# A change to a kernel

A Trainium2 kernel in raw Bass. Each change is traced through the code before it is run; then its result is given, and at the end why.

## The inputs

From the reference program:

~~~python
D_MODEL = 1024
BATCH = 1
SEQ = 512
DEPTH = 1
GRID_W = 64
CTX_LEN = 256
D_MIX = D_MODEL
RET_DIM = 64
RET_WIDTH = D_MIX // 2
RET_HEADS = RET_WIDTH // RET_DIM
RWKV_DIM = 64
RWKV_WIDTH = D_MIX - RET_WIDTH
RWKV_HEADS = RWKV_WIDTH // RWKV_DIM
DECAY_LORA = 64
ICLR_LORA = 64
GATE_LORA = 128
CHUNK = 128
CONV_W = 3
N_EXPERTS = 16
EC_CAPACITY = 2
D_EXPERT = D_MODEL
ROPE_BASE = 10000.0
NORM_EPS = 1e-6
RWKV_GN_EPS = 64e-5
RET_COLS = 5 * RET_WIDTH
RWKV_SPLITS = (RWKV_WIDTH, RWKV_WIDTH, RWKV_WIDTH, DECAY_LORA, DECAY_LORA, ICLR_LORA, GATE_LORA, GATE_LORA)
RWKV_COLS = sum(RWKV_SPLITS)
D_IN = RET_COLS + RWKV_COLS
DEPTH_2 = 2
N_MIXERS = 3
HEAD_DIM = 64
EPS = 1e-6
NEG_INF = -1e30
A_HEADS = D_MODEL // HEAD_DIM
A_WINDOWS = (128, 512, 2048)
A_DILATIONS = (1, 4, 16)
A_GROUPS = len(A_WINDOWS)
ROPE_THETA = 500000.0
ROPE_DIMS = HEAD_DIM // 4
B_CONV_WIDTH = 3
C_Q_HEADS = D_MODEL // HEAD_DIM
C_KV_HEADS = 4
C_THETA = 10000.0
Q_BLOCK = 128
D_FF = 4 * D_MODEL
def setup_inputs(seed=0):
    out = dict(first_inputs(seed))
    for name, value in second_inputs(seed + 1).items():
        if name != "x":
            out[name + "_2"] = value
    return out
def setup_inputs(seed=0):
    import zlib
    import numpy as np
    out = dict(_drawn_inputs(seed))
    spreads = {}
    factors = {'rwkv_lnx_b': 8.0,
     'norm1_2': 2.787,
     'a_q_gain_2': 8.0,
     'a_k_gain_2': 8.0,
     'norm2_2': 3.792}
    for name, (base, spread) in spreads.items():
        noise = np.random.default_rng([zlib.crc32(name.encode()), seed]).standard_normal(out[name].shape)
        drawn = base * np.exp(spread * noise) if base else spread * noise
        out[name] = __import__('jax').numpy.asarray(drawn.astype(out[name].dtype))
    for name, factor in factors.items():
        out[name] = (out[name] * factor).astype(out[name].dtype)
    return out
~~~

## The kernel

This version passes the check below. Parts that the changes do not touch are left out, as marked.

~~~python
from contextlib import ExitStack
import numpy as np
import concourse.bass as bass
from concourse import mybir
F32 = mybir.dt.float32
F32R = mybir.dt.float32r
U32 = mybir.dt.uint32
ALU = mybir.AluOpType
ACT = mybir.ActivationFunctionType
AX = mybir.AxisListType.X
P = 128
D = 1024
KD = D // P
T = 512
TC = 256
TA = T + TC
NT = T // P
NTC = TC // P
HD = 64
CH = 64
# ... lines 21 to 29 left out
CAP = 2 * T // E_N
FF = 4 * D
GRID_W = 64
SLOTS = 5
PW = 256
ROWS = 2
WIDE = 512
HK = KD // 2
HALO = 64
# ... lines 39 to 41 left out
class Tally:
    def __init__(self, sem):
        self.sem, self.n = sem, 0
# ... lines 45 to 48 left out
    def mark(self, ins):
        self.n += 1
        ins.then_inc(self.sem, 1)
    def settle(self, eng):
        eng.wait_ge(self.sem, self.n)
class Stream:
    def __init__(self, nc, slots, lo, hi, full, used, hi_ready, lo_ready, formed):
        self.nc, self.slots, self.lo, self.hi = nc, slots, lo, hi
        self.full, self.used, self.hi_ready, self.lo_ready, self.formed = full, used, hi_ready, lo_ready, formed
        self.panels, self.landed, self.shape, self.slot, self.before = [], [], [], [], []
        self.items, self.split = [], []
# ... lines 60 to 64 left out
    def add_slots(self, slots, full):
        first = len(self.items)
# ... lines 67 to 70 left out
        return len(self.slots)
    def add_single_slots(self, n, full):
        first = self.add_slots([None] * n, full) - n
        self.holder[first:] = [float("inf")] * n
        return list(range(first, first + n))
    def place(self, pieces, shape, n_slot, ends, slot=None):
        p = len(self.panels)
        s = min(range(n_slot), key=lambda i: self.holder[i]) if slot is None else slot
        self.slot.append(s)
        self.before.append(self.holder[s] if self.counts[s] else -1)
        if self.holder[s] != float("inf"):
            self.holder[s] = ends
        self.counts[s] += 16 * len(pieces)
        self.panels.append(pieces)
# ... lines 85 to 93 stand in the diff
            units = [(self.hi_at + i) % HI_UNITS for i in range(n)]
            self.hi_at = (self.hi_at + n) % HI_UNITS
            item.hi = units[0] * HI_UNIT
            item.hi_before = max(self.hi_holder[i] for i in units)
            for i in units:
                self.hi_holder[i] = len(self.items)
# ... lines 100 to 112 stand in the diff
    def add_matrix(self, w, rows, c0, c1, split=True, n_slot=SLOTS):
        for c in range(c0, c1, PW):
            self.add((w[rows:rows + D, c:min(c + PW, c1)], 0), split=split, n_slot=n_slot)
    def add_wide(self, w, rows, c0, c1):
        for c in range(c0, c1, WIDE):
            for r in range(rows, rows + D, D // 2):
                self.add((w[r:r + D // 2, c:c + WIDE], 0), row=WIDE)
    def add_seven(self, w, rows, turn):
        t = len(self.items)
        pair = [self.place(((w[rows:rows + D // 2, c:c + WIDE], 0),), (HK, WIDE, WIDE), SLOTS, end) for c, end in ((0, t + 1), (WIDE, t + 5))]
        part = lambda buf, c, r: self.view(buf(self.slot[pair[c]]), pair[c])[:, r::2]
        raw = lambda c, r: lambda: part(lambda s: self.slots[s], c, r)
        low = lambda c, r: lambda: part(lambda s: self.lo[:, s], c, r)
        own = lambda i: (lambda: self.own[:, i], lambda: self.own_lo[:, i])
# ... lines 127 to 151 stand in the diff
        V.tensor_tensor(t2, b22, t1, ALU.subtract).then_inc(self.formed, 1)
        dve.wait_ge(self.formed, group.n + 3)
        V.tensor_tensor(t4, b21, t2, ALU.subtract).then_inc(self.formed, 1)
    def view(self, buf, p, used=False):
        k, row, w = self.shape[p]
        v = buf[:, 0:k * row].rearrange("p (k n) -> p k n", k=k)
        return v[:, :, 0:w] if used else v
    def hi_view(self, item):
        k, row, w = item.shape
        return self.hi[:, item.hi:item.hi + k * row].rearrange("p (k n) -> p k n", k=k)
    def load_until(self, sp, n):
        while self.loaded < len(self.panels) and self.before[self.loaded] < n and self.slot[self.loaded] in self.open_slots:
# ... lines 164 to 166 left out
            for src, c in self.panels[p]:
                if c is None:
                    sp.dma_start(self.slots[s], src).then_inc(self.full[s], 16)
# ... lines 170 to 174 left out
    def round_next(self, act):
        item = self.items[self.split[self.rounded]]
        w = item.shape[2]
        if item.formed:
            act.wait_ge(self.formed, item.formed)
        else:
            act.wait_ge(self.full[self.slot[item.panel]], self.landed[item.panel])
        if item.hi_before >= 0:
            act.wait_ge(self.used, item.hi_before + 1)
        self.nc.scalar.copy(self.hi_view(item)[:, :, 0:w], item.raw()[:, :, 0:w]).then_inc(self.hi_ready, 1)
        self.rounded += 1
    def round_until(self, act, n):
        while self.rounded < len(self.split) and self.split[self.rounded] < n:
            self.round_next(act)
    def round_behind(self, act, n, stop):
        while self.rounded < len(self.split) and self.split[self.rounded] < stop and self.items[self.split[self.rounded]].hi_before < n:
            self.round_next(act)
    def reduce_until(self, pool, n):
        while self.reduced < len(self.split) and self.split[self.reduced] < n:
            q = self.reduced
            item = self.items[self.split[q]]
            w = item.shape[2]
# ... lines 197 to 204 stand in the diff
        pe.wait_ge(self.full[self.slot[item.panel]], self.landed[item.panel])
        self.taken += 1
        return item.raw()
    def take_split(self, pe):
        item = self.items[self.taken]
        pe.wait_ge(self.lo_ready, item.order + 1)
        self.taken += 1
        return self.hi_view(item), item.lo()
    def take_split_parts(self, pe):
        item = self.items[self.taken]
        self.taken += 1
        def part(b):
            pe.wait_ge((self.hi_ready, self.lo_ready)[b], item.order + 1)
            return item.lo() if b else self.hi_view(item)
# ... lines 219 to 227 left out
def dense_behind(nc, dst, left, right, ready, stop=KD):
# ... lines 229 to 242 left out
def consts():
# ... lines 244 to 248 left out
    row, column = i[:, None] % CH, i[None, 0:CH]
# ... lines 250 to 277 left out
    own = gamma[2 * np.arange(4)[None] + (i // HD)[:, None]]
# ... lines 279 to 321 left out
def front(nc, g, a, h_all):
    sem, st = g.sem, g.stream
# ... lines 324 to 340 left out
    step = Tally(sem("front_steps"))
    rows = param_rows(a)
    g.col = {}
    for n, group in enumerate(rows):
# ... lines 345 to 348 left out
    halves = (slice(0, 2), slice(64, 66))
    n_tile = NT + NTC
    with ExitStack() as tmp, nc.Block() as block:
        sb = lambda n, s: tmp.enter_context(nc.sbuf_tensor(n, s, F32))
        raw = sb("param_rows", [P, 3, P])
# ... lines 354 to 356 left out
        junk, warm = sb("pre_mix_sq", [P, 2, D]), sb("pre_mix_warm", [P, 1])
        xn = sb("pre_mix_xn", [P, n_tile, D])
# ... lines 359 to 371 left out
        def _(pool):
            nc.gpsimd.memset(raw[:], EPS).then_inc(padded, 1)
            nc.gpsimd.memset(g.ones[:], 1.0)
        @block.scalar
        def _(act):
            act.dma_start(g.ident[:], a["c_ident"]).then_inc(loaded[0], 16)
            act.wait_ge(padded, 1)
            for n, group in enumerate(rows):
                at = 0
                for name, k, src in group:
                    if name.endswith("_al"):
                        act.dma_start(raw[at:at + 1, n, 0:64], src.rearrange("(k n) -> k n", k=1)).then_inc(loaded[1], 16)
                    else:
                        act.dma_start(raw[at:at + k, n, :], src.rearrange("(k n) -> k n", n=P)).then_inc(loaded[min(n, 1)], 16)
# ... lines 386 to 393 left out
            for n, x in enumerate(tiles):
# ... lines 395 to 397 left out
                nc.scalar.activation(junk[:, n % 2, :], x, ACT.Square, accum_out=ms[:, n:n + 1]).then_inc(squares, 1)
# ... lines 399 to 403 left out
            for i in range(2 * KD):
# ... lines 405 to 408 left out
                nc.scalar.copy(h_all[:, i % KD, (lat, ctx)[i // KD]], acc[i % 3][:, 0:nt * P]).then_inc(kept_turned, 1)
        @block.tensor
        def _(pe):
            def turn(i):
# ... lines 413 to 421 left out
            nc.tensor.transpose(params[:, 0, :], raw[:, 0, :], g.ident[:]).then_inc(params_turned, 1)
            pe.wait_ge(silu_ready, 1)
            for n in range(n_panel):
# ... lines 425 to 427 left out
                mod_panel(nc, g, part[n % 2], w, halves).then_inc(st.used, 1)
# ... lines 429 to 443 left out
        def _(dve):
# ... lines 445 to 454 left out
            def normed(n):
                dve.wait_ge(rooted, n + 1)
                step.link(dve, V.reciprocal(rs[:, n:n + 1], rt[:, n:n + 1]))
                V.tensor_scalar(xn[:, n, :], tiles[n], rs[:, n:n + 1], None, ALU.mult).then_inc(scaled, 1)
# ... lines 459 to 477 left out
class FrontTail:
    def __init__(self, nc, g, h_all, h_hi, h_lo):
        self.nc, self.g, self.h_all, self.h_hi, self.h_lo = nc, g, h_all, h_hi, h_lo
        self.modulated = g.sem("pre_mix_modulated")
        self.rounded = g.sem("pre_mix_rounded")
# ... lines 483 to 489 left out
    def round(self, act, i):
        k, t, _ = self.tokens(i)
        act.wait_ge(self.modulated, i + 1)
        self.nc.scalar.copy(self.h_hi[:, k, t], self.h_all[:, k, t]).then_inc(self.rounded, 1)
    def reduce(self, dve, i):
        k, t, _ = self.tokens(i)
        dve.wait_ge(self.rounded, i + 1)
        self.nc.vector.tensor_tensor(self.h_lo[:, k, t], self.h_all[:, k, t], self.h_hi[:, k, t].bitcast(F32), ALU.subtract).then_inc(self.reduced, 1)
class TokenNorm:
    def __init__(self, nc, g, tmp, name, x, banks, gain, permuted, out=None, shift=None, hi=None, lo=None, xn=None, junk=None):
        sb = lambda n, s: tmp.enter_context(nc.sbuf_tensor(name + n, s, F32))
        self.nc, self.g, self.x, self.banks, self.gain, self.shift = nc, g, x, banks, gain, shift
        self.out, self.hi, self.lo = out, hi, lo
        self.order = "c (j p) -> c j p" if permuted else "c (p j) -> c j p"
        self.x_ready = g.sem(name + "_x_ready")
        self.squared = g.sem(name + "_squares")
# ... lines 506 to 508 left out
        self.rounded = g.sem(name + "_rounded")
        self.written = g.sem(name + "_written")
        self.odd_written = g.sem(name + "_odd_written") if hi is None else None
        self.step = Tally(g.sem(name + "_steps"))
        self.junk = sb("_sq", [P, 2, D]) if junk is None else junk
        self.xn = sb("_xn", [P, NT, 2, D // 2]) if xn is None else xn
        self.ms, self.rt, self.rs = (sb(n, [P, NT]) for n in ("_ms", "_rt", "_rs"))
    def square(self, act, j):
        act.wait_ge(self.x_ready, j + 1)
        if j >= 2:
            act.wait_ge(self.squared, j - 1)
        self.nc.scalar.activation(self.junk[:, j % 2], self.x[:, j], ACT.Square, accum_out=self.ms[:, j:j + 1]).then_inc(self.squared, 1)
# ... lines 521 to 523 left out
    def scale(self, dve, j):
# ... lines 525 to 527 left out
        halves = self.x[:, j].rearrange("p (c t) -> p c t", c=2)
        self.nc.vector.tensor_scalar(self.xn[:, j], halves, c, None, ALU.mult).then_inc(self.scaled, 1)
    def turn(self, pe, then=None, busy=(0, 0, 0)):
# ... lines 531 to 562 left out
    def lower(self, dve, k):
        src = self.banks[k % len(self.banks)]
        dve.wait_ge(self.rounded, k + 1)
        self.nc.vector.scalar_tensor_tensor(self.lo[:, k], src, self.gain(k), self.hi[:, k].bitcast(F32), ALU.mult, ALU.subtract).then_inc(self.written, 1)
# ... lines 567 to 575 left out
class PostNorm:
    def __init__(self, nc, g, tmp, name, col, y, row, banks):
        sb = lambda n, s: tmp.enter_context(nc.sbuf_tensor(name + n, s, F32))
        self.nc, self.g, self.col, self.y, self.row, self.banks = nc, g, col, y, row, banks
# ... lines 580 to 582 left out
        self.squared = g.sem(name + "_squares")
# ... lines 584 to 586 left out
        self.step = Tally(g.sem(name + "_steps"))
        self.diag = sb("_diag", [P, KD, P])
        self.junk = sb("_sq", [P, 2, 512])
# ... lines 590 to 609 left out
    def square(self, act, j, c, acc):
        n = self.ahead(j, c)
        if n >= 2:
            act.wait_ge(self.squared, n - 1)
        self.nc.scalar.activation(self.junk[:, n % 2], acc, ACT.Square, accum_out=self.ms[:, j, c:c + 1]).then_inc(self.squared, 1)
# ... lines 615 to 626 left out
    def add(self, dve, j, x, x_ready):
        c = self.rs[:, j:j + 1]
        dve.wait_ge(self.rooted, j + 1)
        self.step.link(dve, self.nc.vector.reciprocal(c, self.rt[:, j:j + 1]))
        dve.wait_ge(self.taken, self.ahead(j, 1) + 1)
        halves = x[:, j].rearrange("p (c t) -> p c t", c=2)
        self.nc.vector.scalar_tensor_tensor(halves, self.y[:, j], c, halves, ALU.mult, ALU.add).then_inc(x_ready, 1)
def retention_inputs(nc, g, tail, hT, q_tok, k_tok, v_tok, gates, rope, loads):
    sem, st = g.sem, g.stream
# ... lines 636 to 641 left out
    step = Tally(sem("ret_rope_steps"))
    with ExitStack() as tmp, nc.Block() as block:
# ... lines 644 to 654 left out
        def _(pe):
            def first(r):
# ... lines 657 to 743 left out
def retention_states(nc, g, q_tok, k_tok, v_tok, qT, kT, S, fade, hop):
    sem = g.sem
# ... lines 746 to 749 left out
    step = Tally(sem("ret_state_steps"))
    n_chunk = NTC + NT
    jobs = [(x, hp) for hp in range(4) for x in "qk"]
    with ExitStack() as tmp, nc.Block() as block:
# ... lines 754 to 757 left out
        def _(pe):
            def turn(n):
# ... lines 760 to 818 left out
def retention(nc, g, tmp, qT, kT, v_tok, gates, S, near, reach, latT):
    sem, p0 = g.sem, g.stream.taken
# ... lines 821 to 824 left out
    squared = sem("ret_squared")
# ... lines 826 to 830 left out
    step = Tally(sem("ret_norm_steps"))
# ... lines 832 to 842 left out
    by_half = lambda x: x.rearrange("p (b i t) -> p b i t", b=2, i=2)
# ... lines 844 to 906 left out
        V = nc.vector
# ... lines 908 to 962 left out
def conv(nc, dve, step, g, idx, out, parts, n=P):
    w = [x[0:n] for x in conv_taps(g, idx)]
    for src, t0, ln in parts:
        step.mark(nc.vector.tensor_scalar(out[0:n, t0:t0 + ln], src[0:n], w[1], None, ALU.mult))
    step.settle(dve)
    for src, t0, ln in parts:
# ... lines 969 to 971 left out
    for src, t0, ln in parts:
# ... lines 973 to 976 left out
    sem, st = g.sem, g.stream
    p0 = st.taken
    lat, ctx = slice(TC, TA), slice(0, TC)
    step = Tally(sem("rw_conv_steps"))
# ... lines 981 to 984 left out
    banks = [(5, 0, 1, 2), (3, 4, 5, 0), (1, 2, 3, 4), (5, 0, 1, 2)]
# ... lines 986 to 1102 left out
class RwkvPrep:
    def __init__(self, nc, g, hp, f, low, par, restart, temps, banks):
        nm = f"rw{hp}_"
        self.nc, self.g, self.hp, self.f, self.low, self.par, self.restart = nc, g, hp, f, low, par, restart
        self.banks = banks
# ... lines 1108 to 1121 left out
        self.step = Tally(g.sem(nm + "prep_steps"))
# ... lines 1123 to 1159 left out
        dst = (self.sg + (self.ic,))[i]
# ... lines 1161 to 1193 left out
        V = self.nc.vector
# ... lines 1195 to 1197 left out
        V = self.nc.vector
# ... lines 1199 to 1203 left out
        V, sg, (e0, e1, e2) = self.nc.vector, self.sg[d], self.ex[d]
# ... lines 1205 to 1215 left out
        V, f = self.nc.vector, self.f
# ... lines 1217 to 1221 left out
        V = self.nc.vector
# ... lines 1223 to 1230 left out
        V, f, (e0, e1, e2) = self.nc.vector, self.f, self.ex[d]
# ... lines 1232 to 1236 left out
    def carries(self, dve, d):
        V, f = self.nc.vector, self.f
        NB = TA // CH
        dve.wait_ge(self.exps_out, 4 * d + 1)
        self.step.link(dve, V.tensor_tensor(f.pe[:, d], f.pc[:, d], f.pn[:, d], ALU.mult))
        for s0, s1, n0 in ((0, NB - 1, 1),) if d == 0 else ((1, NBC, 0), (NBC + 1, NB, NBC), (0, 1, NB - 1)):
# ... lines 1243 to 1245 left out
class RwkvOut:
    def __init__(self, nc, g, hp, f, low, par, latT, banks):
        nm = f"rwo{hp}_"
        self.nc, self.g, self.hp, self.f, self.low, self.par, self.latT, self.banks = nc, g, hp, f, low, par, latT, banks
# ... lines 1250 to 1253 left out
        self.squared = g.sem(nm + "squared")
# ... lines 1255 to 1259 left out
        self.step = Tally(g.sem(nm + "steps"))
# ... lines 1261 to 1297 left out
    def finish(self, dve, i):
        V, step, d = self.nc.vector, self.step, i // 3
# ... lines 1300 to 1307 left out
        if i % 3 == 0:
            dve.wait_ge(self.rooted, d + 1)
            ins = V.scalar_tensor_tensor(y, y, self.col("lnx_w"), self.sq[:, d], ALU.mult, ALU.mult)
        elif i % 3 == 1:
            ins = V.scalar_tensor_tensor(y, y, self.col("lnx_b"), self.f.bonus, ALU.add, ALU.add)
        else:
            dve.wait_ge(self.gated, d + 1)
            ins = V.tensor_tensor(y, y, self.banks[2][d][:], ALU.mult)
# ... lines 1316 to 1318 left out
        nm = f"rwm{hp}_"
# ... lines 1320 to 1324 left out
        self.step = Tally(g.sem(nm + "steps"))
        self.halves = (slice(0, 2), slice(64, 66))
        self.part = part[0:98, 0:self.n_panel * HD].rearrange("r (n c) -> r n c", n=self.n_panel)
        self.turn = [b[:, 0:2 * self.n_panel].rearrange("p (n c) -> p n c", c=2) for b in banks]
# ... lines 1329 to 1349 left out
    def add(self, dve):
        V, g, hp, step = self.nc.vector, self.g, self.hp, self.step
        dve.wait_ge(self.turned, 1)
        c0 = (2 + hp) * KD
        for ins in mod_add(self.nc, g, c0, self.turn):
            step.mark(ins)
        step.settle(dve)
        gains = lambda i: g.cols[:, g.col["gains"] + i * KD:g.col["gains"] + (i + 1) * KD]
        if hp == 2:
            step.link(dve, V.tensor_scalar(g.ffn_scale[:], g.mod[:, c0:c0 + KD, :], 1.0, None, ALU.add))
            step.mark(V.tensor_tensor(g.ffn_scale[:], g.ffn_scale[:], gains(2).unsqueeze(2).to_broadcast([P, KD, 2]), ALU.mult))
        elif hp in (0, 3):
            step.mark(V.tensor_tensor(g.post[:, hp // 3], g.mod[:, c0:c0 + KD, 0], gains(1 + 2 * (hp // 3)), ALU.mult))
def rwkv_scan(nc, g, hp, f, tri, prep_of, out_of, spare, mixed):
    sem = g.sem
    nm = f"rws{hp}_"
    NB, NL = TA // CH, T // CH
# ... lines 1367 to 1375 left out
    step = Tally(sem(nm + "steps"))
# ... lines 1377 to 1382 left out
    with ExitStack() as tmp, nc.Block() as block:
# ... lines 1384 to 1400 left out
        both = [carve(2 * NB) for _ in range(2)]
# ... lines 1402 to 1405 left out
        T1, At, S = AK, AK, E1
        E = [E0, E1]
        bank = [tmp.enter_context(nc.psum_tensor(f"{nm}q{r}", [P, 2, T], F32)) for r in range(3)]
# ... lines 1409 to 1411 left out
        st, p0 = g.stream, g.stream.taken
# ... lines 1413 to 1426 left out
        own = lambda h, s: (h, s)
# ... lines 1428 to 1436 left out
        def four_tiles(lo=0, hi=NB):
# ... lines 1438 to 1448 left out
        def _(pe):
# ... lines 1450 to 1452 left out
            def crossing(d, name, outs, h, s, w=CH):
                row = outs(h, s)[0]
# ... lines 1455 to 1460 left out
            def half_product(name, d, x, xs, y, outs):
                for h, s in four_tiles(0, NB // 2):
                    row, i = xs(h, s + NB // 2 * int(name[1]))
# ... lines 1464 to 1647 left out
        def _(dve):
# ... lines 1649 to 1651 left out
            def run(name, d):
# ... lines 1653 to 1690 left out
                elif name[0] == "S":
                    n = int(name[1:])
                    s, s1 = order[d][n], order[d][n + 1]
# ... lines 1694 to 1726 left out
        def _(act):
# ... lines 1728 to 1747 left out
            for job in act_jobs[1:]:
# ... lines 1749 to 1758 left out
                elif mixed and job == "T2":
                    st.round_until(act, p0 + mods.n_panel + 1)
                    x, hi, lo = mixed
# ... lines 1762 to 1776 left out
        def _(pool):
# ... lines 1778 to 1788 left out
            if mixed:
                st.reduce_until(pool, p0 + mods.n_panel + 1)
                x, hi, lo = mixed
# ... lines 1792 to 1801 left out
    st = g.stream
# ... lines 1803 to 1836 left out
def project_rows(nc, g, name, part, x, norm_of, banks, begun=False, x_after=None, xn=None, junk=None):
    st = g.stream
    first = 1 if begun else 0
# ... lines 1840 to 1845 left out
        norm = norm_of(tmp, [b[:] for b in banks], xn=xn, junk=junk)
# ... lines 1847 to 1896 left out
def project_mixed(nc, g, name, xT, part, x, x_loads, loads, post_of, norm_of, acc, w_r, fold, rows_bank, logit):
    st = g.stream
# ... lines 1899 to 1901 left out
    rounded = g.sem(name + "_rounded")
# ... lines 1903 to 1905 left out
    with ExitStack() as tmp, nc.Block() as block:
        norm = norm_of(tmp, acc[0:4])
# ... lines 1908 to 1914 left out
        halves = [slice(0, T // 2), slice(T // 2, T)]
# ... lines 1916 to 2002 left out
def router(nc, g, h2T, bank, logits, spare, count_up, xq, raw, h2, sel, aff, aff_parts, late_slots):
    sem, st = g.sem, g.stream
# ... lines 2005 to 2021 left out
    step = Tally(sem("router_steps"))
    rounds = CAP // 8
    with ExitStack() as tmp, nc.Block() as block:
        sb = lambda n, s, dt=F32: tmp.enter_context(nc.sbuf_tensor("router_" + n, s, dt))
# ... lines 2026 to 2145 left out
    for first, units in ((0, (("down", 2), ("gate", 4))), (2, (("gate", 5), ("up", 5))), (4, (("gate", 7), ("up", 7)))):
# ... lines 2147 to 2152 left out
def experts(nc, g, xq, xn, ye, selT, h2, sel, aff_parts, gu, hid, aff_col, spare_slots):
    sem, st = g.sem, g.stream
# ... lines 2155 to 2160 left out
    hidden = sem("moe_hidden_ready")
    rounded = sem("moe_down_rounded")
# ... lines 2163 to 2170 left out
    with ExitStack() as tmp, nc.Block() as block:
        acc = {kind: [tmp.enter_context(nc.psum_tensor(f"moe_{kind}{h}", [P, 512], F32)) for h in range(2)] for kind in ("gate", "up")}
        turn = [tmp.enter_context(nc.psum_tensor(f"moe_t{i}", [P, 512], F32)) for i in range(2)]
# ... lines 2174 to 2186 left out
        def _(pe):
            last_turned, u = -1, 0
            def early(t, i):
                nonlocal u
                for kind, n in steps[t][i]:
# ... lines 2192 to 2196 left out
                    if kind in ("second", "half"):
                        slots = slice(4 * CAP, 8 * CAP) if kind == "second" else slice(8 * CAP, 16 * CAP)
# ... lines 2199 to 2288 left out
        def _(dve):
            V = nc.vector
            def hide(q):
# ... lines 2292 to 2296 left out
            def keep(t):
                u = int(counts[t])
                for kind, n in [x for chunk in steps[t] for x in chunk]:
# ... lines 2300 to 2321 left out
                    else:
                        dve.wait_ge(step_kept, u - 7)
                        ins = V.tensor_tensor(xn[:, n], xn[:, n], bank, ALU.add)
# ... lines 2325 to 2347 left out
    st = g.stream
# ... lines 2349 to 2351 left out
        norm = norm_of(tmp, [b[:] for b in banks])
# ... lines 2353 to 2406 left out
PER_GROUP = 6 * NT
# ... lines 2408 to 2419 left out
def dilated(nc, g, f, groups, acc, spill, tables, restore, moves, num, md, o_tok, o_hi, o_lo, others, ahead):
    sem, st = g.sem, g.stream
# ... lines 2422 to 2444 left out
    step = Tally(sem("a_steps"))
# ... lines 2446 to 2456 left out
    with ExitStack() as tmp, nc.Block() as block:
# ... lines 2458 to 2486 left out
        def _(pe):
# ... lines 2488 to 2534 left out
            def score(u):
# ... lines 2536 to 2541 left out
                for i, j in enumerate(tiles(u)):
                    first = j * P if near else HALO + j * P
                    if not near:
                        pieces = [(j, j + 1)]
                    else:
                        pieces = [(j - 1, j + 1)] if j else [(NT - 1, NT), (0, 1)]
# ... lines 2548 to 2555 left out
            def turn(u, e):
# ... lines 2557 to 2628 left out
        def _(act):
            def empty(m):
# ... lines 2631 to 2645 left out
                if part % 3 < 2:
# ... lines 2647 to 2652 left out
                    nc.scalar.activation(groups[n].sq[:, j], flat(acc[j][:]), ACT.Square).then_inc(sq_written, 1)
                nc.scalar.copy((f.q, f.k, groups[n].v)[part % 3][:, j, :], flat(acc[j][:])).then_inc(emptied, 1)
# ... lines 2655 to 2657 left out
            def write_q(n, hp):
# ... lines 2659 to 2661 left out
                nc.scalar.copy(f.qT[:, hp, HALO:HALO + T], flat(tp[:])).then_inc(q_written, 1)
# ... lines 2663 to 2670 left out
            def copy(u, e):
                n = 2 * u + e
                act.wait_ge(turned, n + 1)
                if n >= 2:
                    act.wait_ge(applied, n - 1)
                nc.scalar.copy(f.pT[e][:], tp[:]).then_inc(copied, 1)
# ... lines 2677 to 2679 left out
            def round_out(half, c):
                act.wait_ge(o_turned, 4 * half + c + 1)
                nc.scalar.copy(o_hi[half][:, c], flat((sc[c % 2] if half else tp)[:])).then_inc(o_rounded, 1)
# ... lines 2683 to 2722 left out
        def _(dve):
# ... lines 2724 to 2727 left out
            def maxima(u, e):
# ... lines 2729 to 2739 left out
                V.tensor_reduce(groups[n].md[:, js[0]:js[-1] + 1, 0, h], x, AX, ALU.max, negate=True).then_inc(maxed, 1)
            by_pair = lambda x: x.rearrange("p j e d -> p e j d")
            def keep(n, hp):
                dve.wait_ge(applied, 2 * (group_units[n][(hp + 1) * len(group_units[n]) // 4 - 1] + 1))
                V.tensor_copy(by_pair(groups[n].num[:, :, 2 * hp:2 * hp + 2, :]), pv[:]).then_inc(kept, 1)
# ... lines 2745 to 2774 left out
            def rotate(i, h=slice(0, GH)):
# ... lines 2776 to 2785 left out
                V.tensor_tensor(x1, prod[0], prod[1], ALU.subtract).then_inc(normed, 1)
                V.tensor_tensor(x2, prod[2], prod[3], ALU.add).then_inc(normed, 1)
                dve.wait_ge(normed, 2 * (i + 1) + (2 if h.start else 0))
            def first_shift():
# ... lines 2790 to 2794 left out
                V.tensor_tensor(wt[:], every(top[:], 3), low, ALU.subtract).then_inc(shifted, 1)
# ... lines 2796 to 2809 left out
            def pair_shift():
# ... lines 2811 to 2814 left out
                V.tensor_tensor(wt[:, 0:2], every(top[:], 2), low[:, 0:2], ALU.subtract).then_inc(shifted, 1)
# ... lines 2816 to 2825 left out
            def last_shift(i):
# ... lines 2827 to 2830 left out
                V.tensor_tensor(wd[:, 1, :, h], wt[:, 0, :, h], low[:, 2, :, h], ALU.subtract).then_inc(shifted, 1)
# ... lines 2832 to 2851 left out
            def reduce_out(half, c):
                dve.wait_ge(o_rounded, 4 * half + c + 1)
                V.tensor_tensor(o_lo[half][:, c], flat((sc[c % 2] if half else tp)[:]), o_hi[half][:, c].bitcast(F32),
                                ALU.subtract).then_inc(o_lowered, 1)
# ... lines 2856 to 2914 left out
def norm_slots(i):
    first = PER_GROUP * (i // 2) + 8 * (i % 2 + 1)
    return (first, first + 1, first + 2) if i == 2 * N_GROUP - 1 else (first, first + 2, first + 4)
N_UP = FF // PW
N_DOWN = N_UP // 2
SEVEN = ((0, 0, 0, 0), (1, 1, 0, 0), (4, 0, 0, 1), (3, 1, 1, 1), (5, 0, 1, 1), (6, 1, 0, 1), (2, 0, 1, 0))
FRESH = (0, 1, 3)
def mlp_order():
    order = [("up", 0), ("up", 1)]
    for n in range(N_DOWN):
        order += [("up", u) for u in (2 * n + 2, 2 * n + 3) if u < N_UP] + [("down", n)]
    return order
def mlp(nc, g, nm, yT, x, banks, ahead, groups, norm_of=None, store=None):
    sem, st = g.sem, g.stream
    p0 = st.taken
    order = mlp_order()
    at = [p0 + int(n) for n in np.cumsum([0] + [1 if kind == "up" else len(SEVEN) for kind, _ in order])]
    stop = at[-1] + (1 if norm_of else 0)
# ... lines 2933 to 2954 stand in the diff
            st.load_until(sp, at[-1])
            if store:
                for j in range(NT):
                    sp.wait_ge(added, j + 1)
                    sp.dma_start(store[1][:, j], x[:, j]).then_inc(store[0], 16)
                sp.wait_ge(store[0], 16 * NT)
        @block.tensor
        def _(pe):
            for kind, n in order:
# ... lines 2964 to 2970 stand in the diff
                            dense_behind(nc, up[0][0][:], left, right, lambda k: ahead.ready(pe, k))
                        else:
                            last = dense(nc, up[n % 2][h][:], left, right)
                    last.then_inc(st.used, 1)
                    continue
                pe.wait_ge(hidden, 2 * n + 2)
                for i, (block_of, chain, _, _) in enumerate(SEVEN):
                    w = st.take_split(pe)
                    for s in range(2):
                        if i >= 2:
                            pe.wait_ge(drained, 14 * n + 2 * (i - 2) + s + 1)
                        elif n:
                            pe.wait_ge(drained, 14 * (n - 1) + 2 * (6, 5)[i] + s + 1)
                        for a, b in ((0, 0), (0, 1), (1, 0)):
                            for k in range(2):
                                last = nc.tensor.matmul(acc[chain][s][:], hid_parts[a][:, (2 * n + k) % 4, block_of, s * P:(s + 1) * P], w[b][:, k, :],
# ... lines 2987 to 3020 stand in the diff
                    if j:
                        norm.root(act, j - 1)
                norm.root(act, NT - 1)
                for k in range(LEAD):
                    norm.round(act, k)
        @block.vector
        def _(dve):
# ... lines 3028 to 3048 stand in the diff
                    dve.wait_ge(st.used, at[t] + i + 1)
                else:
                    dve.wait_ge(filled, 7 * n + i + 1)
                before = max([j for j in range(i) if SEVEN[j][2:] == (row, c)], default=-1)
                if before >= 0:
                    dve.wait_ge(drained, 14 * n + 2 * before + s + 1)
                elif n:
                    dve.wait_ge(drained, 14 * (n - 1) + 2 * max(j for j in range(7) if SEVEN[j][2:] == (row, c)) + s + 1)
                d = x[:, 2 * row + s, c * WIDE:(c + 1) * WIDE]
                last = V.tensor_tensor(d, d, acc[chain][s][:], ALU.add)
                if n + 1 < N_DOWN or i < 5:
                    last.then_inc(drained, 1)
                else:
                    last.then_inc(norm.x_ready if norm else added, 1)
            for k in range(LEAD, KD):
# ... lines 3064 to 3086 stand in the diff
                for k in range(LEAD):
                    norm.lower(dve, k)
    return norm
def gated_conv(nc, g, yT, z_hi, z_lo, banks, ahead, x, norm_of):
    sem, st = g.sem, g.stream
    p0 = st.taken
    emptied = sem("gc_emptied")
    copied = sem("gc_b_c_copied")
    rounded = sem("gc_rounded")
    step = Tally(sem("gc_steps"))
# ... lines 3097 to 3099 left out
    n_chunk, n_panel = D // PW, 2 * D // WIDE
    p1 = p0 + 3 * n_chunk
    with ExitStack() as tmp, nc.Block() as block:
# ... lines 3103 to 3107 left out
        norm = norm_of(tmp, [b[:] for b in banks])
# ... lines 3109 to 3149 left out
        def _(act):
            def split(c):
                act.wait_ge(emptied, c + 1)
                nc.scalar.copy(z_hi[:, 2 * c:2 * c + 2], z[:, c % 2]).then_inc(rounded, 1)
# ... lines 3154 to 3178 left out
        def _(dve):
# ... lines 3180 to 3183 left out
            def lower(c):
                dve.wait_ge(rounded, c + 1)
                V.tensor_tensor(z_lo[:, 2 * c:2 * c + 2], z[:, c % 2], z_hi[:, 2 * c:2 * c + 2].bitcast(F32), ALU.subtract).then_inc(lowered, 1)
# ... lines 3187 to 3228 left out
def program(nc, a, out):
    with ExitStack() as ctx:
        g = Buffers()
        g.sb = lambda n, s, dt=F32: ctx.enter_context(nc.sbuf_tensor(n, s, dt))
        g.sb_in = lambda stack, n, s, dt=F32: stack.enter_context(nc.sbuf_tensor(n, s, dt))
        g.passing = []
        def sem(name):
            g.passing.append(nc.alloc_semaphore(name=name))
            return g.passing[-1]
# ... lines 3238 to 3241 left out
        def twin(name, shape, dtype, side="left"):
            size = 4 * int(np.prod(shape[1:]))
            return nc.alloc_sbuf_tensor_at(name, shape, dtype, offset=nc.sbuf_base - size if side == "left" else nc.sbuf_top)
        g.twin = twin
        g.sem = sem
# ... lines 3247 to 3290 left out
        for kind, q in expert_order():
            if (kind, q) == ("down", 2):
                spare_slots = set(range(st.add_slots([None] * 2, more(2)) - 2, len(st.slots)))
            for i in range(N_CHUNK):
                for e in (2 * q, 2 * q + 1):
                    p = len(st.panels) - first_expert
                    st.add_rows(expert_weights[kind][e], i, slot=homes.get(p), n_slot=SLOTS if p < 15 else None)
        for half in range(2):
            for grp in range(3):
                for part in range(3):
                    c0 = (grp * 3 + part) * D + half * 512
                    st.add_wide(a["a_wqkv"], 0, c0, c0 + WIDE)
        st.add_wide(a["a_wo"], 0, 0, D)
        def add_mlp(layer):
# ... lines 3305 to 3311 stand in the diff
        mlp_groups = [add_mlp(0)]
        for c in range(0, D, PW):
            for part in range(3):
                st.add((a["b_win"][:, part * D + c:part * D + c + PW], 0))
        add_rows_first(a["b_wout"])
        mlp_groups.append(add_mlp(1))
        with ExitStack() as first:
            latT = g.sb_in(first, "latT", [P, KD, T])
            lat_lo = g.twin("latT_lo", [P, KD, T], F32R)
            with ExitStack() as mix:
                mix.enter_context(nc.sbuf_tensor("hT_margin", [P, 56], F32, side="right"))
                h_all = mix.enter_context(nc.sbuf_tensor("hT", [P, KD, TA], F32, side="right"))
                h_lo = g.twin("hT_lo", [P, KD, TA], F32R, "right")
                h_hi = mix.enter_context(nc.sbuf_tensor("hT_hi", [P, KD, TA], F32R, side="right"))
# ... lines 3326 to 3406 left out
            halves = lambda x: [x[:, 4 * i:4 * i + 4, :].rearrange("p k t -> p (k t)") for i in range(2)]
            by_token = lambda x: x.rearrange("(p j) d -> p j d", j=NT)
            late = ctx.enter_context(ExitStack())
            with ExitStack() as moe:
# ... lines 3411 to 3413 left out
                xn = xs[:].rearrange("p (n t) -> p n t", t=WIDE)
# ... lines 3415 to 3422 left out
                with ExitStack() as tmp:
# ... lines 3424 to 3428 left out
                    with ExitStack() as head:
                        w_r = head.enter_context(nc.sbuf_tensor("w_router", [P, KD, 32], F32))
                        mix = xn[:, 0:2 * NT].rearrange("p (j c) t -> p j c t", c=2)
                        row = g.sb_in(head, "post_mix_row", [P, D])
# ... lines 3433 to 3445 left out
                    hid = g.sb_in(work, "moe_hid", [P, 2, KD, P])
# ... lines 3447 to 3458 left out
                row = g.sb_in(moe, "post_ffn_row", [P, D])
# ... lines 3460 to 3470 left out
            with ExitStack() as att:
# ... lines 3472 to 3503 left out
                groups = [Buffers() for _ in range(6)]
# ... lines 3505 to 3514 left out
                ahead = project_rows(nc, g, "a_wo", lambda i, k: (o_hi, o_lo)[i][k // 4][:, k % 4], x, normed("norm2_0", "norm2", 0, True), banks, True,
                             x_after=(x_restored, 16),
                             xn=flat[:, 0:NT * D].rearrange("p (j c d) -> p j c d", j=NT, c=2), junk=flat[:, NT * D:6 * D].rearrange("p (j d) -> p j d", j=2))
# ... lines 3518 to 3536 left out
    for name, shape in _FLAT.items():
# ... lines 3538 to 3550 left out
~~~

## The check

Each version is built for the chip and then run in the instruction-level simulator with its race detector on. The run must end, and the outputs must be finite and agree with the reference within bounds. A version can fail by a data race, a semaphore race, a deadlock, NaN or inf, wrong values, a read of memory that it has not written, or a refusal by the build. The simulator fills memory that was never written with NaN and refuses most reads of bytes that still belong to an earlier tile. The race detector takes semaphore waits and drains, with what follows from them, as order. Queue order serves between TensorE's matmuls and transposes, except in the row-tile case below; on another engine it does not order a compute instruction's write after an earlier compute instruction's read, whatever the distance. It also counts as data races, when nothing orders them, two engines on one PSUM bank and 32-partition quadrant, reads included; two matmuls from different row tiles of one tiling mode into one bank and quadrant; and two Pool instructions in which different Q7 cores both read or both write the same 16 partitions, the cores being counted from each operand's start partition. A wait on an engine's compute instruction covers its earlier compute instructions. Most reads of SBUF or PSUM bytes last written under another tensor's name are refused, padding included.

## Change 1, to the kernel above

~~~diff
--- before.py
+++ after.py
@@ -85,9 +85,9 @@
         self.landed.append(self.counts[s])
         self.shape.append(shape)
         return p
-    def add_item(self, split, shape, raw, lo, panel=None, formed=0, settled=0):
+    def add_item(self, split, shape, raw, lo, panel=None, formed=0, settled=0, halves=False):
         item = Buffers()
-        item.shape, item.raw, item.lo, item.panel, item.formed, item.settled = shape, raw, lo, panel, formed, settled
+        item.shape, item.raw, item.lo, item.panel, item.formed, item.settled, item.halves = shape, raw, lo, panel, formed, settled, halves
         if split:
             n = -(-shape[0] * shape[1] // HI_UNIT)
             self.hi_at += -self.hi_at % n
@@ -100,13 +100,13 @@
             item.order = len(self.split)
             self.split.append(len(self.items))
         self.items.append(item)
-    def one_item(self, p, split):
+    def one_item(self, p, split, halves=False):
         s = self.slot[p]
         lo = (lambda: self.view(self.lo[:, s], p)) if split else None
-        self.add_item(split, self.shape[p], lambda: self.view(self.slots[s], p), lo, panel=p)
-    def add(self, *pieces, split=True, row=PW, n_slot=SLOTS):
+        self.add_item(split, self.shape[p], lambda: self.view(self.slots[s], p), lo, panel=p, halves=halves)
+    def add(self, *pieces, split=True, row=PW, n_slot=SLOTS, halves=False):
         shape = (pieces[0][0].shape[0] // P, row, sum(src.shape[1] for src, _ in pieces))
-        self.one_item(self.place(pieces, shape, n_slot, len(self.items)), split)
+        self.one_item(self.place(pieces, shape, n_slot, len(self.items)), split, halves)
     def add_rows(self, w, i, slot=None, n_slot=None):
         src = w.rearrange("(p k) n -> p (k n)", p=P)[:, i * ROWS * D:(i + 1) * ROWS * D]
         self.one_item(self.place(((src, None),), (ROWS, D, D), n_slot or len(self.slots), len(self.items), slot), False)
@@ -127,25 +127,23 @@
         shape = (HK // 2, WIDE, WIDE)
         group = Buffers()
         group.pair, group.first, group.n = pair, t, self.n_formed
-        group.b, group.t = [[raw(c, r) for c in range(2)] for r in range(2)], [own(i)[0] for i in (0, 1, 2 + turn)]
+        group.b, group.t = [[raw(c, r) for c in range(2)] for r in range(2)], [own(3 * turn + i)[0] for i in range(3)]
         t1, t3, t2, t4 = range(group.n + 1, group.n + 5)
         self.n_formed = t4
         self.add_item(True, shape, raw(0, 0), low(0, 0), panel=pair[0], settled=t1)
         self.add_item(True, shape, raw(0, 1), low(0, 1), panel=pair[0], settled=t4)
-        self.add_item(True, shape, *own(1), formed=t2, settled=t4)
-        self.add_item(True, shape, *own(0), formed=t1, settled=t2)
+        self.add_item(True, shape, *own(3 * turn + 1), formed=t2, settled=t4)
+        self.add_item(True, shape, *own(3 * turn), formed=t1, settled=t2)
         self.add_item(True, shape, raw(1, 0), low(1, 0), formed=t3, settled=t3)
         self.add_item(True, shape, raw(1, 1), low(1, 1), panel=pair[1], settled=t2)
-        self.add_item(True, shape, *own(2 + turn), formed=t4, settled=t4)
+        self.add_item(True, shape, *own(3 * turn + 2), formed=t4, settled=t4)
         return group
-    def form_seven(self, dve, group, behind):
+    def form_seven(self, dve, group):
         V = self.nc.vector
         (b11, b12), (b21, b22) = ([x() for x in r] for r in group.b)
         t1, t2, t4 = (x() for x in group.t)
         for p in group.pair:
             dve.wait_ge(self.full[self.slot[p]], self.landed[p])
-        if behind is not None:
-            dve.wait_ge(self.used, behind.first + 4)
         V.tensor_tensor(t1, b12, b11, ALU.subtract).then_inc(self.formed, 1)
         V.tensor_tensor(b12, b22, b12, ALU.subtract).then_inc(self.formed, 1)
         dve.wait_ge(self.formed, group.n + 1)
@@ -197,8 +195,12 @@
             if item.settled:
                 pool.wait_ge(self.formed, item.settled)
             pool.wait_ge(self.hi_ready, q + 1)
-            self.nc.gpsimd.tensor_tensor(item.lo()[:, :, 0:w], item.raw()[:, :, 0:w],
-                                         self.hi_view(item)[:, :, 0:w].bitcast(F32), ALU.subtract).then_inc(self.lo_ready, 1)
+            n_part = 2 if item.halves else 1
+            for i in range(n_part):
+                k = slice(i * item.shape[0] // n_part, (i + 1) * item.shape[0] // n_part)
+                last = self.nc.gpsimd.tensor_tensor(item.lo()[:, k, 0:w], item.raw()[:, k, 0:w],
+                                                    self.hi_view(item)[:, k, 0:w].bitcast(F32), ALU.subtract)
+            last.then_inc(self.lo_ready, 1)
             self.reduced += 1
     def take(self, pe):
         item = self.items[self.taken]
@@ -2933,22 +2935,26 @@
     positive = sem(nm + "_relu_ready")
     squared = sem(nm + "_squared")
     combined = sem(nm + "_hidden_combined")
-    rounded = sem(nm + "_rounded")
+    own_rounded, sums_rounded = sem(nm + "_own_rounded"), sem(nm + "_sums_rounded")
+    up_free = sem(nm + "_up_free")
     hidden = sem(nm + "_hidden_ready")
     filled = sem(nm + "_filled")
     drained = sem(nm + "_drained")
     step = Tally(sem(nm + "_steps"))
     with ExitStack() as tmp, nc.Block() as block:
-        hid = tmp.enter_context(nc.sbuf_tensor(nm + "_hid", [P, 4, 7, T // 2], F32))
-        hid_lo = g.twin(nm + "_hid_lo", [P, 4, 7, T // 2], F32R)
+        slots = lambda x: x[:, WIDE:].rearrange("p (u b t) -> p u b t", u=4, b=7)
+        hid_row = tmp.enter_context(nc.sbuf_tensor(nm + "_hid", [P, WIDE + 14 * T], F32))
+        hid_lo = slots(g.twin(nm + "_hid_lo", [P, WIDE + 14 * T], F32R))
+        hid = slots(hid_row)
         hid_hi = tmp.enter_context(nc.sbuf_tensor(nm + "_hid_hi", [P, 4, 7, T // 2], F32R))
-        own = tmp.enter_context(nc.sbuf_tensor(nm + "_own", [P, 4, HK // 2, WIDE], F32))
-        st.own, st.own_lo = own, g.twin(nm + "_own_lo", [P, 4, HK // 2, WIDE], F32R)
-        hid_parts = (hid_hi[:], hid_lo[:])
+        own = tmp.enter_context(nc.sbuf_tensor(nm + "_own", [P, 6, HK // 2, WIDE], F32))
+        st.own, st.own_lo = own, g.twin(nm + "_own_lo", [P, 6, HK // 2, WIDE], F32R)
+        hid_parts = (hid_hi[:], hid_lo)
         up, acc = [banks[0:2], banks[2:4]], [banks[4:6], banks[6:8]]
-        by_half = lambda u, h: hid[:, u % 4, 0:6:5] if h == 0 else hid[:, u % 4, 1:3]
+        hidden_at = lambda n: [n] if n < 2 else [n - 1, n] if n % 2 == 0 and n > 2 else [n] if n == 2 else []
         from_up = lambda u, h: up[u % 2][h][:].rearrange("p (i t) -> p i t", i=2)
-        norm = norm_of(tmp, [b[:] for b in banks]) if norm_of else None
+        norm = norm_of(tmp, [b[:] for b in banks], xn=hid_row[:, 0:NT * D].rearrange("p (j c d) -> p j c d", j=NT, c=2),
+                       junk=own[:, 0:2].rearrange("p i k n -> p i (k n)")) if norm_of else None
         added = sem(nm + "_tiles_added")
         @block.sync
         def _(sp):
@@ -2964,7 +2970,7 @@
                 if kind == "up":
                     w = st.take_split(pe)
                     if n >= 2:
-                        pe.wait_ge(squared, n - 1)
+                        pe.wait_ge(up_free, n - 1)
                     for h in range(2):
                         left, right = lambda a, k: w[a][:, k, h * P:(h + 1) * P], lambda b, k: yT[b][:, k, :]
                         if n + h == 0:
@@ -2987,34 +2993,42 @@
                                                         start=(i in FRESH and a + b + k == 0), stop=(a + k == 2), skip_group_check=i not in FRESH)
                         last.then_inc(st.used if s else filled, 1)
             if norm:
-                pe.wait_ge(squared, N_UP)
+                pe.wait_ge(up_free, N_UP)
                 norm.turn(pe, busy=(0, 9, 0))
         @block.gpsimd
         def _(pool):
             st.reduce_until(pool, stop)
         @block.scalar
         def _(act):
-            def round_hidden(u):
+            def relu(u):
+                for h in range(2):
+                    last = nc.scalar.activation(hid[:, u % 4, 2 * h:2 * h + 2], from_up(u, h), ACT.Relu)
+                last.then_inc(positive, 1)
+            def round_own(u):
+                act.wait_ge(squared, u + 1)
+                nc.scalar.copy(hid_hi[:, u % 4, 0], from_up(u, 0)[:, 0])
+                nc.scalar.copy(hid_hi[:, u % 4, 1:3], from_up(u, 1)).then_inc(own_rounded, 1)
+            def round_sums(u):
                 act.wait_ge(combined, u + 1)
-                nc.scalar.copy(hid_hi[:, u % 4], hid[:, u % 4]).then_inc(rounded, 1)
+                nc.scalar.copy(hid_hi[:, u % 4, 3:7], hid[:, u % 4, 3:7]).then_inc(sums_rounded, 1)
             for k in range(LEAD, KD):
                 ahead.round(act, k)
             st.round_until(act, p0 + 2)
             for t, (kind, n) in enumerate(order):
                 if kind == "up":
                     act.wait_ge(st.used, at[t] + 1)
-                    for h in range(2):
-                        last = nc.scalar.activation(by_half(n, h), from_up(n, h), ACT.Relu)
-                    last.then_inc(positive, 1)
+                    relu(n)
                     st.round_behind(act, at[t] + 1, stop)
-                    if n % 2 == 0 or n == 1:
-                        round_hidden(n)
+                    for u in hidden_at(n):
+                        round_own(u)
+                        round_sums(u)
                     continue
                 for i in range(len(SEVEN)):
                     act.wait_ge(st.used, at[t] + i + 1)
                     st.round_behind(act, at[t] + i + 1, stop)
-                    if i == 1 and 2 * n + 3 < N_UP:
-                        round_hidden(2 * n + 3)
+                    if n + 2 == N_DOWN and i == 0:
+                        round_own(N_UP - 1)
+                        round_sums(N_UP - 1)
             if norm:
                 for j in range(NT):
                     norm.square(act, j)
@@ -3028,21 +3042,26 @@
             V = nc.vector
             def square(u):
                 dve.wait_ge(positive, u + 1)
-                for h in range(2):
-                    last = V.tensor_tensor(by_half(u, h), by_half(u, h), from_up(u, h), ALU.mult)
+                for src, i, dst in ((from_up(u, 0)[:, 0], 0, from_up(u, 0)[:, 0]), (from_up(u, 0)[:, 1], 1, hid[:, u % 4, 5]),
+                                    (from_up(u, 1), slice(2, 4), from_up(u, 1))):
+                    last = V.tensor_tensor(dst, hid[:, u % 4, i], src, ALU.mult)
                 last.then_inc(squared, 1)
             def combine(u):
-                a11, a12, a22, s1, s2, a21, s4 = (hid[:, u % 4, i] for i in range(7))
+                s1, s2, s3, s4 = (hid[:, u % 4, i] for i in (3, 4, 5, 6))
+                a11, a12, a21, a22 = from_up(u, 0)[:, 0], from_up(u, 1)[:, 0], s3, from_up(u, 1)[:, 1]
                 dve.wait_ge(squared, u + 1)
                 step.mark(V.tensor_tensor(s1, a21, a22, ALU.add))
                 first = step.n
-                step.mark(V.tensor_tensor(a21, a11, a21, ALU.subtract))
+                step.mark(V.tensor_tensor(s3, a11, a21, ALU.subtract))
                 dve.wait_ge(step.sem, first)
                 step.link(dve, V.tensor_tensor(s2, s1, a11, ALU.subtract))
                 V.tensor_tensor(s4, a12, s2, ALU.subtract).then_inc(combined, 1)
             def lower(u):
-                dve.wait_ge(rounded, u + 1)
-                V.tensor_tensor(hid_parts[1][:, u % 4], hid[:, u % 4], hid_hi[:, u % 4].bitcast(F32), ALU.subtract).then_inc(hidden, 1)
+                dve.wait_ge(own_rounded, u + 1)
+                V.tensor_tensor(hid_parts[1][:, u % 4, 0], from_up(u, 0)[:, 0], hid_hi[:, u % 4, 0].bitcast(F32), ALU.subtract)
+                V.tensor_tensor(hid_parts[1][:, u % 4, 1:3], from_up(u, 1), hid_hi[:, u % 4, 1:3].bitcast(F32), ALU.subtract).then_inc(up_free, 1)
+                dve.wait_ge(sums_rounded, u + 1)
+                V.tensor_tensor(hid_parts[1][:, u % 4, 3:7], hid[:, u % 4, 3:7], hid_hi[:, u % 4, 3:7].bitcast(F32), ALU.subtract).then_inc(hidden, 1)
             def drain(n, t, i, s):
                 _, chain, row, c = SEVEN[i]
                 if s:
@@ -3064,23 +3083,27 @@
                 ahead.lower(dve, k)
             for t, (kind, n) in enumerate(order):
                 if kind == "up":
-                    if n % 2 == 0 and 0 < n:
-                        st.form_seven(dve, groups[n // 2 - 1], groups[n // 2 - 2] if n > 2 else None)
-                    if n % 2 == 0 or n == 1:
-                        square(n)
-                        combine(n)
-                        lower(n)
+                    hide = hidden_at(n)
+                    for u in hide:
+                        square(u)
+                        combine(u)
+                        if u == n and n % 2 == 0 and n:
+                            st.form_seven(dve, groups[n // 2 - 1])
+                        lower(u)
                     continue
-                u = 2 * n + 3
                 for i in range(len(SEVEN)):
-                    if u < N_UP and i < 3:
-                        (square, combine, lower)[i](u)
                     for s in range(2):
                         drain(n, t, i, s)
                         if norm and n + 1 == N_DOWN and i == 6:
                             norm.scale(dve, s)
-                    if n + 2 == N_DOWN and i == 3:
-                        st.form_seven(dve, groups[n + 1], groups[n])
+                    if n + 2 == N_DOWN:
+                        if i == 0:
+                            square(N_UP - 1)
+                            combine(N_UP - 1)
+                        elif i == 1:
+                            lower(N_UP - 1)
+                        elif i == 2:
+                            st.form_seven(dve, groups[n + 1])
             if norm:
                 norm.scale(dve, 2)
                 norm.scale(dve, 3)
@@ -3305,7 +3328,7 @@
             groups = []
             for kind, n in mlp_order():
                 if kind == "up":
-                    st.add((a["mlp_w1"][layer][:, n * PW:(n + 1) * PW], 0))
+                    st.add((a["mlp_w1"][layer][:, n * PW:(n + 1) * PW], 0), halves=True)
                 else:
                     groups.append(st.add_seven(a["mlp_w2"][layer], n * D // 2, n % 2))
             return groups
~~~

### Trace

1. Hunks in order.
- `add_item`, `one_item`, `add`: a `halves` flag is passed through.
- `add_seven`: `own` slots become `3*turn+i`, six in all.
- `form_seven`: the wait `dve.wait_ge(self.used, behind.first + 4)` is removed.
- `reduce_until`: the Pool subtract is split in two along k; only the last part increments `lo_ready`.
- `mlp` semaphores: `rounded` becomes `own_rounded` and `sums_rounded`; `up_free` is new.
- Buffers: `hid_row` is [P, 7680], `hid` and `hid_lo` start at column 512, `own` has 6 slots, and the norm's `xn` and `junk` alias `hid_row` and `own[:, 0:2]`.
- PE: waits on `up_free` instead of `squared`.
- ScalarE: `relu` writes `hid` slots 0 to 3; `round_own` reads the `up` banks; `round_sums`; new schedule `hidden_at`.
- VectorE: `square` writes into the `up` banks, `combine` and `lower` read them; new schedule.
- `add_mlp`: up panels get `halves=True`.

2. Constants. N_UP = 4096/256 = 16, N_DOWN = 8. The order is up0, up1, up2, up3, down0, up4, up5, down1, and so on, to up14, up15, down6, down7. `hidden_at`: 0→[0], 1→[1], 2→[2], 3→[], 4→[3,4], 5→[], 6→[5,6], 14→[13,14], 15→[]. Unit 15 is handled in down6. All 16 units are covered once, in rising order, so the counts `u + 1` are right.

3. Shapes and legality. 14*T = 7168 = 4*7*256, matching `slots`. `xn` takes columns 0:4096 of 7680. `junk` is [P, 2, 1024], as HK//2*WIDE = 1024. In `square`, each `tensor_tensor` has one SBUF input, one PSUM input and an fp32 output; `combine` has one PSUM input per instruction (`a22`, `a11`, `a11`, `a12`), and so does `lower`. The Trainium skill, PSUM — Partial Sum Buffer, allows VectorE at most one PSUM tensor input and 4-byte writes, which holds here. SBUF grows by 2 KiB (`hid_row`) and 8 KiB (`own`) and loses the norm's own `xn` (16 KiB) and `junk` (8 KiB) where a norm exists; the total cannot be formed.

4. Pool halves. The two subtracts cover k 0:4 and 4:8 on all 128 partitions, every operand starting at partition 0, so each core keeps its own 16 partitions. The byte ranges are disjoint, and the wait on the last instruction covers the first. This closes.

5. PSUM banks, first trip, u = 0. The banks are `up[0][0]` = banks[0] and `up[0][1]` = banks[1].
- ScalarE: `act.wait_ge(st.used, at[0] + 1)`, `relu(0)` reads both banks, `positive` = 1.
- VectorE: `square(0)` waits `positive >= 1`, reads and writes both banks, `squared` = 1.
- ScalarE: `round_own(0)` has one wait, `act.wait_ge(squared, u + 1)`. It then reads banks[0] columns 0:256 and all of banks[1].
- VectorE: `combine(0)` has the same wait, `dve.wait_ge(squared, u + 1)`. Its first instruction, `V.tensor_tensor(s1, a21, a22, ALU.add)`, reads `a22 = from_up(u, 1)[:, 1]`, banks[1] columns 256:512. The next two read `a11` in banks[0], the last reads `a12` in banks[1].

6. Does anything order `round_own(0)` against `combine(0)`? `round_own` does not wait on `combined`; that wait stands in `round_sums`, which comes after both copies. `combine` waits only on `squared` and `step.sem`, both raised by VectorE itself; the wait on `own_rounded` stands in `lower`, after `combine`. Between `relu(0)` and `round_own(0)` ScalarE runs `round_behind`, whose waits are on `formed`, `full` and `used`. At this point those name DMA loads, or PE work on item `at[0]` or earlier, since `hi_before < at[t] + 1`. `form_seven` first runs at n = 2, after `combine(0)`, but a formed item can be rounded here only if ScalarE waits on `formed`, which needs `lower(0)` and so `own_rounded`; that would be a deadlock, not an order, and step 8 considers it. So both engines are released by the same increment and read the same banks on all four quadrants. The check counts two engines on one bank and quadrant as a race, reads included, and the Trainium skill, PSUM — Partial Sum Buffer, reports a collision for a ScalarE read against a VectorE read even on disjoint columns. This is a data race on banks[0] and banks[1], and it recurs for every u up to 15.

7. The rest of the bank traffic. `lower(u)` waits `own_rounded >= u + 1` before reading the banks, so it follows ScalarE's copies. PE's up n waits `up_free >= n - 1`, raised by the last bank read of `lower(n-2)`, which covers `square`, `combine` and, through `own_rounded`, ScalarE. For n = 5: `up_free >= 4` needs `lower(3)`, issued at order step up4, which needs only PE's up4. That closes without a cycle.

8. Deadlock elsewhere. PE's down0 waits `hidden >= 2` and `lo_ready` of group 0; `form_seven(groups[0])` is issued at n = 2 after `combine(2)`, before `lower(2)`. Down6 waits `hidden >= 14`, met at step up14. Down7 waits `hidden >= 16`, from `lower(15)` at i = 1 of down6. Whether `round_behind` reaches a formed item too early depends on HI_UNITS, which is left out.

9. The removed wait in `form_seven`. Group g writes `own` slots last used by group g−2. Group g is formed at step n = 2g+2, after VectorE's drains of down(g−2), whose last wait on `st.used` is `st.used >= at[t] + 7`. For g = 2: step up6 follows down0 and down1 in the order. For g = 7: formed in down6, after down5's drains. PE's reads of `own_lo` in group g−2 are therefore finished.

10. Reuse of `hid`. `relu(u)` overwrites slots 0 to 3 of `u % 4` with no wait of its own. For u = 4 the last users are PE's down0 (reading `hid_lo`, the same bytes) and `lower(0)`. ScalarE has waited for PE's up4, which follows down0, which waited `hidden >= 2`. For u = 6, down1 precedes up6 likewise. In `combine`, `s1` is slot 3, which `square` read as relu data; the wait on `squared` covers that read. The bytes were last written under the `_hid_lo` name, but `relu` writes them before any read under `hid`.

11. Arithmetic. Slot 1 holds relu of a21, squared into slot 5; a11, a12, a22 are squared in place in PSUM. Slots 0, 1, 2 of `hid_hi` take a11, a12, a22, as in the old layout; slots 3 to 6 are s1, s2, a11−a21, s4. The values match the earlier version.

12. Norm aliases. `norm.scale(dve, 0)` writes `hid_row` 0:1024 at i = 6 of down7; down7 reads units 2 and 3, from column 512 + 2*1792 = 4096 upward, so `xn` does not overlap them. `junk` is group 6's `own` slots, finished before `x_ready` rises.

13. Weighing. No printed operand is illegal, so the build should accept the kernel. The first fault in reach is that of step 6: `round_own(0)` and `combine(0)` touch banks[0] and banks[1] from two engines with no semaphore between them, on every schedule, at the first unit of the first MLP. The forecast is a data race, a PSUM bank conflict.

Verdict before the run: it fails with a data race (chance of passing: 4 in 100).

### Result

The version failed with a data race.

~~~text
PsumBankConflict: PSUM bank conflict (core 0): Activation READ(late0) and the earlier DVE READ(late0) both use PSUM bank 0, partitions 0-31, and nothing orders them: the earlier instruction is DVE instruction #1307 and engine Activation is only synchronized with DVE instructions through #1305.
Prior Instruction I-22314 : DVE TensorTensor out=[dt.float32@mlp0_hid_set+1792:[[7680, 128], [1, 256]]] in=[dt.float32@late0_set:[[512, 128], [1, 256]], dt.float32@mlp0_hid_set+1792:[[7680, 128], [1, 256]]] op=AluOpType.subtract  update:S[mlp0_steps]++1
Current Instruction I-21882 : ACT TensorCopy wait:S[mlp0_squared]>=1 out=[dt.float32r@mlp0_hid_hi_set:[[7168, 128], [1, 256]]] in=[dt.float32@late0_set:[[512, 128], [1, 256]]] 
~~~

## Trying a fix

Step 6 of the trace found this fault. The Activation copy with `mlp0_squared` >= 1 is `round_own(0)`; the DVE subtract that updates `mlp0_steps` is in `combine(0)`; both read `late0`, PSUM bank 0, and Activation is ordered only through DVE #1305, before #1307. `round_own` must wait for `combined`.

~~~diff
--- before.py
+++ after.py
@@ -3006,5 +3006,5 @@
                 last.then_inc(positive, 1)
             def round_own(u):
-                act.wait_ge(squared, u + 1)
+                act.wait_ge(combined, u + 1)
                 nc.scalar.copy(hid_hi[:, u % 4, 0], from_up(u, 0)[:, 0])
                 nc.scalar.copy(hid_hi[:, u % 4, 1:3], from_up(u, 1)).then_inc(own_rounded, 1)
~~~

`combined` is raised by the last instruction of `combine(u)`, so the wait covers all its bank reads and those of `square(u)`; `lower(u)` still waits for `own_rounded`. `combine(u)` needs nothing from `round_own(u)`, so no cycle is added, and unit 15 uses the same function. What remains is a hidden fault: `round_behind` at up4 might reach an item of group 1 that `form_seven` forms only after `lower(3)`, depending on the left-out `HI_UNITS`. The SBUF total is also unknown, though the build got through. Chance of passing: 77 in 100.

The patched version passed the check.

The run confirms that `act.wait_ge(combined, u + 1)` in `round_own` closes the race. It also shows that the early wait on `formed`, feared in the forecast from the left-out `HI_UNITS`, ends in no deadlock there. The patched version was not run on a chip. This is a cure; it gives up the overlap of the rounding copies with `combine`, which the shared banks forbid in large part. The wait in `round_sums` is now redundant.

## Why change 1 failed

The rule, from the check and the Trainium skill, PSUM — Partial Sum Buffer, which agree: two engines may not touch one bank and quadrant unordered, reads included. Before the change, `combine` read SBUF only and `round_hidden` waited on `combined`, so neither met the other in a bank.

A chip would be harmed when the reads overlap in time (not run): the skill page reports `PSUM_COLLISION`, status 1004, and wrong data for colliding readers.

The trace in hindsight. Step 6 decided it, with the right cause. Step 3 has one slip, which changes nothing: its "and so does `lower`" fails for the last subtract of `lower`, which reads `hid` and `hid_hi` in SBUF and has no PSUM input. Step 6's "recurs for every u up to 15" rests for u = 2 on the left-out HI_UNITS: `form_seven(groups[0])` follows `combine(2)`, so a wait on `formed` in `round_behind` could order that pair. The message shows bank 0 at u = 0 only. Steps 3 and 8 left the space total and an early wait on `formed` open; the patched version keeps those lines and passed, so both close for the build and the simulator. The trace named no second fault, and the run showed none.

To carry over. When a change makes two engines access one PSUM bank and quadrant, even only to read, check that waits or drains order every such pair of accesses. A common increment that releases both engines does not by itself order one against the other.
